# A change to a kernel

A Trainium2 kernel in raw Bass. Each change is traced through the code before it is run; then its result is given, and at the end why.

## The inputs

From the reference program:

~~~python
D_MODEL = 1024
BATCH = 1
SEQ = 256
DEPTH = 2
HEAD_DIM = 64
N_SB = 6
N_DSA = 6
N_IDX = 8
IDX_DIM = 64
TOPK_MAX = 256
N_HG = 4
HG_DK = 128
HG_DV = 64
D_FF = 4 * D_MODEL
ROPE_THETA = 500000.0
ROT_DIM = HEAD_DIM // 4
Q_BLOCK = 128
HG_CHUNK = 64
EPS = 1e-6
F_MIN = 1e-12
NEG = -1e30
W_SB = N_SB * HEAD_DIM
W_DSA = N_DSA * HEAD_DIM
W_HF = N_HG * HG_DK
W_HV = N_HG * HG_DV
IDX_SCALE = (IDX_DIM * N_IDX) ** -0.5
SPLITS = (W_SB, W_SB, W_SB,
          W_DSA, HEAD_DIM, HEAD_DIM,
          N_IDX * IDX_DIM, IDX_DIM, N_IDX,
          W_HF, W_HF, W_HV, W_HV,
          D_MODEL, D_MODEL, D_MODEL)
D_IN = sum(SPLITS)
DEPTH_2 = 1
MEM_LEN = 256
GRID_W = 64
NA_HEADS = D_MODEL // (2 * HEAD_DIM)
NA_WIN_ROWS = 8
NA_WIN_COLS = 16
DIL_PAIRS = ((128, 1), (512, 4), (2048, 16))
DIL_GROUPS = len(DIL_PAIRS)
DIL_HEADS_PER_GROUP = D_MODEL // (4 * HEAD_DIM)
DIL_HEADS = DIL_GROUPS * DIL_HEADS_PER_GROUP
DIL_BLOCK = 128
MEM_HEADS = 4
T5_BUCKETS = 32
T5_MAX_DIST = 1024
def setup_inputs(seed=0):
    out = dict(first_inputs(seed))
    for name, value in second_inputs(seed + 1).items():
        if name != "x":
            out[name + "_2"] = value
    return out
def setup_inputs(seed=0):
    import zlib
    import numpy as np
    out = dict(_drawn_inputs(seed))
    spreads = {}
    factors = {'norm_mix': 3.234,
     'qn_dsa': 5.829,
     'kn_dsa': 6.961,
     'hgrn_lb': 3.562,
     'hgrn_onorm': 4.469,
     'g_mix_2': 8.0,
     'qk_gain_2': 4.251,
     't5_table_2': 4.041,
     'g_mem_2': 8.0,
     'b_r1_2': 64.0,
     'b_r2_2': 34.768,
     'na_rpb_2': 4.558,
     'g_ffn_2': 8.0}
    for name, (base, spread) in spreads.items():
        noise = np.random.default_rng([zlib.crc32(name.encode()), seed]).standard_normal(out[name].shape)
        drawn = base * np.exp(spread * noise) if base else spread * noise
        out[name] = jnp.asarray(drawn.astype(out[name].dtype))
    for name, factor in factors.items():
        out[name] = (out[name] * factor).astype(out[name].dtype)
    return out
~~~

## The kernel

This version passes the check below. Parts that the changes do not touch are left out, as marked.

~~~python
import math
from contextlib import ExitStack
import numpy as np
import concourse.bass as bass
from concourse import mybir
F32 = mybir.dt.float32
U32 = mybir.dt.uint32
ALU = mybir.AluOpType
ACT = mybir.ActivationFunctionType
AX = mybir.AxisListType
P = 128
T = 256
NT = T // P
D = 1024
KD = D // P
# ... lines 16 to 20 left out
N_SB, N_DSA, N_IDX, N_HG, HG_DV, HG_CHUNK = 6, 6, 8, 4, 64, 64
# ... lines 22 to 38 left out
N_EXP, N_GRP, EPG = 32, 4, 8
# ... lines 40 to 42 left out
CAP = 32
QUADS = N_EXP // 4
QCH = 12
MSLOTS = 8
EXP_SLOT = (3, 0, 4, 5, 6, 7, 1, 2)
# ... lines 48 to 107 left out
        past += weights[x[0]]
    out += [("g", g) for g in range(g, 24)]
    return out
MIX = mixer_steps()
# ... lines 112 to 144 stand in the diff
    with ctx:
        ctx.enter_context(nc.allow_non_contiguous_dma(reason="parameter columns of a few KiB"))
        def sb(name, shape, dt=F32):
            return ctx.enter_context(nc.sbuf_tensor(name, shape, dt))
# ... lines 149 to 151 left out
        ring = sb("ring", [P, SLOTS, KD, 512])
        cst = sb("cst", [P, CW])
        x = sb("x", [P, NT, D])
# ... lines 155 to 157 left out
        REGION = 27584
        region = sb("region", [P, REGION])
        class Cutter:
            def __init__(self, tile, end, at=0):
                self.tile, self.end, self.at = tile, end, at
            def cut(self, *dims):
                n = math.prod(dims)
                v = self.tile[:, self.at:self.at + n]
                self.at += n
                assert self.at <= self.end, self.at
                if len(dims) == 2:
                    v = v.rearrange("p (a b) -> p a b", a=dims[0])
                elif len(dims) == 3:
                    v = v.rearrange("p (a b c) -> p a b c", a=dims[0], b=dims[1])
                return v
        c_ = Cutter(cst, CW).cut
        ident, negtri, negones = c_(P), c_(P), c_(P)
# ... lines 175 to 181 left out
        slot_no = c_(CAP)
        p_ = Cutter(par, 1160).cut
        g_mix, g_mlp = p_(DEPTH, KD), p_(DEPTH, KD)
        g_mix2, g_mem2, g_ffn2 = p_(KD), p_(KD), p_(KD)
        lbraw = p_(DEPTH, N_HG)
        qn, kn, onorm = p_(DEPTH, HD), p_(DEPTH, HD), p_(DEPTH, HD)
        qkg = p_(6, HD)
        rbias = p_(36)
        wr = p_(KD, 36)
        s_ = Cutter(small, 512).cut
# ... lines 192 to 197 stand in the diff
        ss14, sd14, r14 = s_(NT, 7), s_(NT, 7), s_(NT, 7)
        ss8, sd8, r8 = s_(8), s_(8), s_(8)
        iw = s_(NT, N_IDX)
        top8 = s_(8)
        mx = s_(3, 2, 2)
        nmax, esum, rsum = s_(3, 2), s_(3, 2), s_(3, 2)
        seg_ss, seg_sd, seg_r = s_(NT, 12), s_(NT, 12), s_(NT, 12)
        A = Cutter(region, REGION)
        sqT, skT, sv = A.cut(3, T), A.cut(3, T), A.cut(NT, 384)
        E = [Cutter(region, REGION, 1024 * j).cut(N_HG, T) for j in range(2)]
# ... lines 208 to 256 left out
        hT_flat = hT[:, :, :].rearrange("p k t -> p (k t)")
# ... lines 258 to 265 left out
            return PP[:, c // 4, T * (c % 4):T * (c % 4) + T]
        X = Cutter(region, 9216)
        xn3 = X.cut(NT, D)
        at_pick = X.at
# ... lines 270 to 278 stand in the diff
        rl = X.cut(NT, 36)
        grp = [X.cut(NT, N_GRP) for _ in range(6)]
        fine = [X.cut(NT, N_EXP) for _ in range(6)]
        one = [X.cut(NT, 1) for _ in range(12)]
        gateT = X.cut(T)
        zeros = X.cut(P)
        gain_row = X.cut(D)
        S = Cutter(region, at_put0, at_pick)
        aT = [S.cut(4, T) for _ in range(2)]
        gate = [S.cut(T) for _ in range(2)]
        sgm = [S.cut(T) for _ in range(2)]
        hm = [S.cut(T) for _ in range(4)]
# ... lines 291 to 294 left out
        na_dram = nc.dram_tensor("na_bias_rows", [GRID, NA_ROW], F32, kind="Internal").ap()
        t5_row_dram = nc.dram_tensor("t5_rows", [12, 512], F32, kind="Internal").ap()
        t5_dram = nc.dram_tensor("t5_bias_rows", [12, P, 512], F32, kind="Internal").ap()
        gate_dram = nc.dram_tensor("gate_rows", [N_EXP, T], F32, kind="Internal").ap()
        bank_full = [sem(f"bank{b}_full") for b in range(8)]
# ... lines 300 to 313 stand in the diff
             "mem_loaded kv_stored kv_loaded dense_turned dense_hT t5_loaded t5_masked t5_stored t5_copied bias_loaded seg_squared seg_sums seg_std seg_normed "
             "router_shifted router_exps gates_made gateT_ready gate_stored aT_ready sig2_ready "
             "dense_rows out_stored na_stored zeros_set gain0_loaded "
             "gain_row_loaded picks_made pick_ready put0_ready h_rows_ready overflow_known experts_up dense_step expert_chunk_used sums_done").split()]
# ... lines 318 to 335 left out
        bk = Banks(bank_full, bank_free)
# ... lines 337 to 339 left out
        def give_turns(l, name, half):
            for j in (2 * half, 2 * half + 1):
                bk.give((l, name, j))
        for l in range(DEPTH):
# ... lines 344 to 358 left out
            if l == 0:
                for g in range(DIL_G):
                    bk.give((2, "t5", g))
            for s in MIX:
                if s[0] in ("g", "rt", "z", "u", "o", "ix", "hl", "hx", "ho", "oht"):
                    bk.give((l,) + s)
                    if s[0] == "g" and s[1] % 4 == 3:
                        used((l, ("g", s[1] // 4)), (l,) + s)
                elif s[0] == "dl":
                    for hh in range(2):
                        bk.give((l, "dl", s[1], 0, hh))
# ... lines 370 to 376 stand in the diff
                if m % 4 == 3:
                    used((l, ("br", m // 4)), (l, "yh", m))
            for n in range(2):
                for i in range(NT):
                    if n and i:
                        give_turns(l, "h2T", 0)
                    bk.give((l, "wo", n, i))
# ... lines 384 to 408 left out
        for l in range(DEPTH):
            duos = []
            for u in range(dpl):
                pair, i = u // 2, u % 2
# ... lines 413 to 418 left out
        for pair in range(KD):
            for i in range(NT):
                if pair < 4:
                    m0 = 2 - 2 * i
                    segs = [(PT[:, pair, :], PT[:, 4 + pair, :], heads_of(PPi, 1024 + P * pair))]
                    bias = [[na_bias[:, 2 * pair + hh, m0:m0 + 4, :].rearrange("p m c -> p (m c)")] for hh in range(2)]
                elif pair < 6:
# ... lines 426 to 428 left out
                    bias = [[dil_rows[:, 0:2, 2 * (pair - 4) + hh, c0:c0 + T], dil_rows[:, 2, 2 * (pair - 4) + hh, c0:c0 + T]]
                            for hh in range(2)]
                else:
                    segs = [(PT[:, 14 + pair, :], PT[:, 16 + pair, :], heads_of(kvi, 256 + P * (pair - 6)))]
                    bias = [[zero_bias]] * 2
# ... lines 434 to 436 left out
        for n, c in enumerate(P_ORDER):
            for i in range(NT):
                bk.give((2, "p", c, i))
                if n == 0 and i == 0:
                    give_turns(2, "hT", 1)
            used((2, ("p", c)), (2, "p", c, 1))
            for c2 in PT_BEHIND.get(n, ()):
                bk.give((2, "pt", c2))
        for s in ATT2_STEPS:
            if s[0] == "dl":
                for part in range(len(att2.parts(s[1]))):
                    for hh in range(2):
                        bk.give((2, "dl", s[1], part, hh))
            elif s[0] == "dt":
# ... lines 451 to 470 stand in the diff
        for q in range(QUADS):
            if q == 0:
                for n in range(2):
                    bk.give_at((2, "xg", 0, n), n)
            for j in range(2):
                bk.give_at((2, "up", q, j), 2 + j)
# ... lines 477 to 501 left out
        norms = [(x, x_there[0], (0, "hT"), g_mix[:, 0, :], hR, junk_mix),
# ... lines 503 to 508 left out
        N_MIX, N_MEM, N_MLP, N_P, N_FFN = (0, 3), 1, (2, 4), 5, 6
        def load_chunk(queue, m):
            q, c = m // QCH, m % QCH
            es = slice(4 * q, 4 * q + 4)
            dst = wslot[EXP_SLOT[m % MSLOTS]].rearrange("p k n -> p (k n)").rearrange("p (e f) -> p e f", e=4)
            if c < 8:
                r0 = 256 * (c % 4)
                src = a["w1_2" if c < 4 else "w3_2"][0, es, r0:r0 + 256, :].rearrange("e (p k) n -> p e (k n)", p=P)
            else:
                r0 = P * (c - 8)
                src = a["w2_2"][0, es, r0:r0 + P, :].rearrange("e p n -> p e n")
            queue.dma_start(dst, src).then_inc(exp_arrive[m][0], 16)
        def load_expert(queue, q, ex):
            src = a[("w1_2", "w3_2", "w2_2")[q % 3]][0, bass.ds(ex, 1), :, :].rearrange("e (k p) n -> p (e k) n", p=P)
            dst = wslot[q]
            if q % 3 == 2:
                dst = dst.rearrange("p k n -> p (k n)").rearrange("p (k n) -> p k n", k=4)
            queue.dma_start(dst, src).then_inc(slot_full[q], 16)
        def load_own_chunks(queue, own):
            for m in own:
# ... lines 529 to 532 left out
                else:
                    queue.wait_ge(*bk.freed((2, "pair", KD - 1)))
# ... lines 535 to 537 left out
        def _(sp):
            sp.dma_start(x[:, :, :], a["x"].rearrange("b (i p) d -> p (b i) d", p=P)).then_inc(x_loaded, 16)
            sp.dma_start(cst[:, :], a["c_main"]).then_inc(consts_loaded, 16)
            for n, (_, l, name, r0, kt, c0, w) in enumerate(chunks):
# ... lines 542 to 546 left out
                if name == "w_br":
                    k = 0
                    for part, kk in (("w_br_sb", 3), ("w_br_dsa", 3), ("w_br_hgrn", 2)):
                        src = a[part][l, :, c0:c0 + w].rearrange("(k p) n -> p k n", p=P)
                        sp.dma_start(s[:, k:k + kk, 0:w], src).then_inc(arrive[n][0], 16)
                        k += kk
                else:
                    src = a[name][l, r0:r0 + kt * P, c0:c0 + w].rearrange("(k p) n -> p k n", p=P)
                    sp.dma_start(s[:, 0:kt, 0:w], src).then_inc(arrive[n][0], 16)
# ... lines 556 to 568 left out
            for r in range(4):
                i, n = r % 2, r // 2
                sp.wait_ge(*bk.freed((2, "y", 2 * i + n)))
                cs = slice(512 * n, 512 * n + 512)
# ... lines 573 to 577 left out
        def _(pool):
            def col(dst, src):
                pool.dma_start(dst, src.rearrange("(k p) -> p k", p=P)).then_inc(params_loaded, 16)
                n_params[0] += 16
            def row(dst, src, w):
                pool.dma_start(dst, src.unsqueeze(0).broadcast_to([P, w])).then_inc(params_loaded, 16)
# ... lines 584 to 603 left out
            for dst, name in ((wr[:, :, 0:N_GRP], "w_r1_2"), (wr[:, :, N_GRP:36], "w_r2_2")):
                pool.dma_start(dst, a[name][0].rearrange("(k p) n -> p k n", p=P)).then_inc(params_loaded, 16)
                n_params[0] += 16
            rows, cols = 15, 31
# ... lines 608 to 613 left out
            pool.dma_start(t5_dram, t5_row_dram.unsqueeze(1).broadcast_to([12, P, 512])).then_inc(t5_copied, 16)
# ... lines 615 to 622 left out
            for r in range(2):
                for h in range(NA_HEADS):
                    src = bass.AP(tensor=na_dram.tensor, offset=(h * rows + 5 - r) * cols + 15,
                                  ap=[[NA_ROW - 1, GRID], [cols, 6], [1, GRID]])
                    pool.dma_start(na_bias[64 * r:64 * r + 64, h, :, :], src).then_inc(bias_loaded, 16)
            for h in range(12):
                src = bass.AP(tensor=t5_dram.tensor, offset=h * P * 512 + 127, ap=[[511, P], [1, 384]])
                pool.dma_start(dil_bias[:, h, :], src).then_inc(bias_loaded, 16)
            pool.wait_ge(*bk.freed((2, "pair", KD - 1)))
            pool.dma_start(gain_row, a["g_ffn_2"].broadcast_to([P, D])).then_inc(gain_row_loaded, 16)
            load_own_chunks(pool, range(1, MSLOTS, 2))
            pool.wait_ge(gateT_ready, 1)
            pool.dma_start(gate_dram, gateT[0:N_EXP, :]).then_inc(gate_stored, 16)
# ... lines 636 to 639 left out
        def _(pe):
            mm, turn = nc.tensor.matmul, nc.tensor.transpose
            def bank_of(key):
                if bk.at[key][1]:
                    pe.wait_ge(*bk.before(key))
                return psum[bk.bank(key)]
            def full(ins, key):
                ins.then_inc(bank_full[bk.bank(key)], 1)
# ... lines 648 to 651 left out
            def wait_freed(keys):
                for k in keys:
                    pe.wait_ge(*bk.freed(k))
# ... lines 655 to 665 left out
            def turned(n, half):
                l, name = norms[n][2]
                wait_freed([(l, name, j) for j in (2 * half, 2 * half + 1)])
# ... lines 669 to 674 left out
            def token_major(key, w, act, i, halves=(0, 1)):
                b, cols = bank_of(key) if 0 in halves else psum[bk.bank(key)], w.shape[2]
                for k in range(4 * halves[0], 4 * halves[-1] + 4):
                    t = mm(b[:, 0:cols], act(k)[:, i * P:(i + 1) * P], w[:, k, :],
                           start=(k == 0), stop=(k == KD - 1))
                if 1 in halves:
                    full(t, key)
# ... lines 682 to 689 left out
            def h_tile(k):
# ... lines 691 to 693 left out
            def attention(at, kind, u):
                segs, i, _ = at.duos[u]
                U = at.first + u
                if kind == "dl":
                    for part, (g0, g1) in enumerate(at.parts(u)):
                        b = [bank_of((at.tag, "dl", u, part, hh)) for hh in range(2)]
                        for g in range(g0, g1):
                            q, kk, _ = segs[g]
# ... lines 702 to 730 left out
            pe.wait_ge(consts_loaded, 16)
            for l in range(DEPTH):
# ... lines 733 to 855 left out
                wait_freed([(l, "o", pr) for pr in range(3)] + [(l, "pair", pr) for pr in range(3)] +
# ... lines 857 to 869 left out
                pe.wait_ge(mix_ready, KD * (l + 1))
# ... lines 871 to 888 left out
                for kb in range(4):
                    for n in range(2):
                        w = arrived((l, ("down", kb, n)))
                        for i in range(NT):
# ... lines 893 to 902 left out
                            elif i == NT - 1:
                                t.then_inc(down_chunk_used, 1)
            for n, c in enumerate(P_ORDER):
# ... lines 906 to 911 left out
                if n in PT_BEHIND:
# ... lines 913 to 915 left out
                    for c2 in PT_BEHIND[n]:
                        b = bank_of((2, "pt", c2))
                        for j in range(2):
                            buf, col = tiles2[2 * c2 + j]
                            for i in range(NT):
                                t = turn(b[:, T * j + i * P:T * j + (i + 1) * P], buf[:, i, col:col + P], ident)
# ... lines 922 to 926 left out
            wait_freed([(2, "pair", pr) for pr in range(KD)])
            for n in range(2):
                w = arrived((2, ("wo", n)))
                for i in range(NT):
# ... lines 931 to 941 stand in the diff
            mm(b[:, 0:32], before, chosen[:, 0, :], start=True, stop=True)
            mm(b[:, 32:64], ones, chosen[:, 0, :], start=True, stop=False)
            mm(b[:, 32:64], before, chosen[:, 1, :], start=False, stop=True)
# ... lines 945 to 968 stand in the diff
                    for k in range(4):
                        for i in range(NT):
                            t = mm(b[:, P * k:P * k + P], xn3_rows[:, i, 2 * n + k // 2, k % 2, :],
                                   picks[:, i, P * q:P * q + P], start=(i == 0), stop=(i == NT - 1))
                    full(t, key)
# ... lines 974 to 980 stand in the diff
                    b = bank_of((2, "up", q, j))
                    if j == 0:
                        wait_freed([(2, "xg", q, n) for n in range(2)])
                    for c in range(4):
                        w = expert_chunk(QCH * q + 4 * j + c).rearrange("p (e k n) -> p e k n", e=4, k=2)
                        for k in range(2):
                            for e in range(4):
                                t = mm(b[32 * e:32 * e + 32, :], xg[:, 2 * c + k, 32 * e:32 * e + 32], w[:, e, k, :],
                                       start=(c == 0 and k == 0), stop=(c == 3 and k == 1))
# ... lines 990 to 995 stand in the diff
                pe.wait_ge(*bk.freed((2, "up", q, 1)))
                for k in range(4):
                    t = turn(b[:, P * k:P * k + P], quad_hid[:, P * k:P * k + P], ident)
                full(t, (2, "turn", q))
                outs = [bank_of((2, "eo", q, n)) for n in range(2)]
                wait_freed([(2, "turn", q)])
                for c in range(4):
                    w = expert_chunk(QCH * q + 8 + c).rearrange("p (e n) -> p e n", e=4)
                    for n in range(2):
                        for e in range(4):
                            t = mm(outs[n][32 * e:32 * e + 32, :], aTq[:, c, 32 * e:32 * e + 32],
                                   w[:, e, 512 * n:512 * n + 512], start=(c == 0), stop=(c == 3))
                        if c == 3:
# ... lines 1009 to 1014 stand in the diff
                        key = (2, "y", 2 * i + n)
                        b = bank_of(key) if q == 0 else psum[bk.bank(key)]
                        t = mm(b[:, :], put[:, q, P * i:P * i + P], yslot[:, 512 * n:512 * n + 512],
# ... lines 1018 to 1064 left out
        def _(act):
            A_ = nc.scalar.activation
            steps = [0]
            def link(ins):
                ins.then_inc(act_step, 1)
                steps[0] += 1
                act.wait_ge(act_step, steps[0])
            def read(key):
                act.wait_ge(*bk.full(key))
                return psum[bk.bank(key)]
            def free(ins, key):
                ins.then_inc(bank_free[bk.bank(key)], 1)
            def norm(n):
                src, there, (l, name), gain, dst, junk = norms[n]
                act.wait_ge(gain0_loaded, 16)
                if n:
                    act.wait_ge(params_loaded, n_params[0])
                for j in (0, 2):
                    b = read((l, name, j))
                    A_(dst[:, 2 * j, :], b[:, 0:T], ACT.Copy, scale=gain[:, 2 * j:2 * j + 1])
                    free(A_(dst[:, 2 * j + 1, :], b[:, T:2 * T], ACT.Copy, scale=gain[:, 2 * j + 1:2 * j + 2]), (l, name, j))
                for w in there[0] + there[1]:
                    act.wait_ge(*w)
                link(A_(junk, src[:, 0, :], ACT.Square, accum_out=ss[:, n, 0:1]))
                t = A_(junk, src[:, 1, :], ACT.Square, accum_out=ss[:, n, 1:2])
                if n in N_MLP:
                    t.then_inc(ss_ready, 1)
                else:
                    link(t)
                    A_(sd[:, n, :], ss[:, n, :], ACT.Sqrt, bias=eps_c, scale=1.0 / D).then_inc(ss_ready, 1)
            def seg_square(j):
# ... lines 1096 to 1104 left out
                src = buf[:, :, col:col + w]
                dst = (squares if j else mem_squares)[:, 0:NT * w].rearrange("p (i f) -> p i f", i=NT)
                A_(dst, src, ACT.Square).then_inc(seg_squared, 1)
            def seg_sqrt(j):
                nh = segments[j][2]
                act.wait_ge(seg_sums, j + 1)
                A_(seg_sd[:, :, 0:nh], seg_ss[:, :, 0:nh], ACT.Sqrt, bias=eps_c, scale=1.0 / HD).then_inc(seg_std, 1)
            def attention(at, kind, u):
                segs, i, _ = at.duos[u]
# ... lines 1114 to 1130 left out
            act.wait_ge(eps_set, 1)
            for l in range(DEPTH):
                norm(N_MIX[l])
                act.wait_ge(rs_ready, N_MIX[l] + 1)
# ... lines 1135 to 1148 left out
                if l == 0:
                    norm(N_MEM)
                    act.wait_ge(rs_ready, N_MEM + 1)
# ... lines 1152 to 1155 left out
                A_(sd14, ss14, ACT.Sqrt, bias=eps_c, scale=1.0 / HD).then_inc(head_std, 1)
                for i in range(NT):
                    free(A_(hv[:, i, :], read((l, "hi", i))[:, 0:T], ACT.Copy, scale=r_[i]), (l, "hi", i))
                for i in range(NT):
                    A_(hsg[i], read((l, "hg", i))[:, 0:T], ACT.Sigmoid, scale=r_[i]).then_inc(sig_ready, 1)
# ... lines 1161 to 1176 left out
                for s in MIX:
# ... lines 1178 to 1182 left out
                    elif kind == "z":
# ... lines 1184 to 1189 left out
                        A_(L, L, ACT.Ln, bias=1.0).then_inc(log1p_ready, 1)
# ... lines 1191 to 1212 left out
                    elif kind == "on":
                        act.wait_ge(o_sums, l + 1)
                        A_(sd8, ss8, ACT.Sqrt, bias=eps_c, scale=1.0 / HD).then_inc(o_std, 1)
# ... lines 1216 to 1228 left out
            act.wait_ge(rs_ready, N_P + 1)
            for n, c in enumerate(P_ORDER):
                if n % 2 == 0:
                    for i in range(NT):
                        free(A_(PP[:, i, 512 * c:512 * c + 512], read((2, "p", c, i))[:, :], ACT.Copy,
                                scale=rs[:, N_P, i:i + 1]), (2, "p", c, i))
# ... lines 1235 to 1237 left out
                        seg_sqrt(j)
                for c2 in PT_BEHIND.get(n, ()):
                    if c2 % 2 == 0:
                        src = read((2, "pt", c2))[:, :].rearrange("p (j t) -> p j t", j=2)
# ... lines 1242 to 1260 stand in the diff
                free(A_(aTq, read(key)[:, :].rearrange("p (k s) -> p k s", k=4), ACT.Copy), key)
                key = (2, "eo", q, 0)
                free(A_(yslot[:, 0:512], read(key)[:, :], ACT.Copy), key)
            act.wait_ge(overflow_known, 1)
            more = act.value_load(overflow[0:1, 0:1], min_val=0, max_val=1)
            with act.If(more > 0):
                for j in range(4):
                    act.wait_ge(dense_turned, j + 1)
                    A_(hT[:, 2 * j:2 * j + 2, :], psum[j][:, :].rearrange("p (k t) -> p k t", k=2), ACT.Copy
# ... lines 1270 to 1280 left out
        def _(dve):
            V = nc.vector
            steps = [0]
            def link(ins):
                ins.then_inc(dve_step, 1)
                steps[0] += 1
                dve.wait_ge(dve_step, steps[0])
            def read(key):
                dve.wait_ge(*bk.full(key))
                return psum[bk.bank(key)]
            def free(ins, key):
                ins.then_inc(bank_free[bk.bank(key)], 1)
            def own(key):
                dve.wait_ge(*bk.freed(key))
            def bc(ap, dims):
                return ap.broadcast_to([P] + dims)
            def norm(n):
                src, there, (l, name), gain, dst, _ = norms[n]
                dve.wait_ge(gain0_loaded, 16)
                if n:
                    dve.wait_ge(params_loaded, n_params[0])
                for j in (1, 3):
                    b = read((l, name, j))
                    V.tensor_scalar(dst[:, 2 * j, :], b[:, 0:T], gain[:, 2 * j:2 * j + 1], None, ALU.mult)
                    free(V.tensor_scalar(dst[:, 2 * j + 1, :], b[:, T:2 * T], gain[:, 2 * j + 1:2 * j + 2], None, ALU.mult),
                         (l, name, j))
                dve.wait_ge(ss_ready, n + 1)
                if n in N_MLP:
                    link(V.tensor_scalar(sd[:, n, :], ss[:, n, :], 1.0 / D, EPS, ALU.mult, ALU.add))
                link(V.reciprocal(rs[:, n, :], sd[:, n, :]))
                if n in N_MIX:
                    l = N_MIX.index(n)
                    for i in range(NT):
                        t = V.tensor_scalar(diag[:, i, :], ident, rs[:, n, i:i + 1], None, ALU.mult)
                    t.then_inc(diag_ready, 1)
                    V.tensor_scalar(rs_idx[:, l, :], rs[:, n, :], IDX_SCALE, None, ALU.mult).then_inc(rs_ready, 1)
                else:
                    V.tensor_copy(sd[:, n, :], rs[:, n, :]).then_inc(rs_ready, 1)
            def seg_sum(j):
# ... lines 1320 to 1322 left out
                src = (squares if j else mem_squares)[:, 0:NT * w].rearrange("p (i h d) -> p i h d", i=NT, h=nh)
                V.tensor_reduce(seg_ss[:, :, 0:nh], src, AX.X, ALU.add).then_inc(seg_sums, 1)
# ... lines 1325 to 1337 left out
            def attention(at, kind, u):
                segs, i, bias = at.duos[u]
                U, w, p = at.first + u, T * len(at.duos[u][0]), at.prb[(at.first + u) % 3]
                parts = at.parts(u)
                if kind == "dl":
# ... lines 1343 to 1347 left out
                    for part, (g0, g1) in enumerate(parts):
                        for hh in range(2):
# ... lines 1350 to 1353 left out
                            free(V.tensor_tensor_reduce(out=o_, in0=z, in1=bias[hh][part], scale=1.0, scalar=-3.0e38,
                                                        op0=ALU.add, op1=ALU.max,
                                                        accum_out=mx[:, U % 3, hh, part:part + 1]), key)
# ... lines 1357 to 1368 left out
            V.memset(eps_c, EPS).then_inc(eps_set, 1)
            dve.wait_ge(consts_loaded, 16)
            def lower_bounds():
                dve.wait_ge(params_loaded, n_params[0])
# ... lines 1373 to 1386 left out
            for l in range(DEPTH):
# ... lines 1388 to 1395 left out
                V.tensor_reduce(ss14, sq14, AX.X, ALU.add).then_inc(head_sums, 1)
# ... lines 1397 to 1421 left out
                V.tensor_tensor(x2, a1, a3, ALU.add).then_inc(R_ready, 1)
# ... lines 1423 to 1442 left out
                if l == 0:
                    for g in range(DIL_G):
                        key, cs = (2, "t5", g), slice(512 * g, 512 * g + 512)
                        free(V.tensor_tensor(t5_rows[:, cs], read(key)[0:4, :], t5_rows[:, cs], ALU.add), key)
                        own(key)
                        V.tensor_copy(t5_rows[:, cs], t5_rows[:, cs]).then_inc(t5_masked, 1)
                for s in MIX:
# ... lines 1450 to 1501 left out
                    elif kind == "lv":
# ... lines 1503 to 1518 left out
                        else:
                            half = HG_CHUNK >> (j - 1)
# ... lines 1521 to 1530 left out
                    elif kind == "lm":
                        j, e = s[1], E[s[1] % 2]
                        half = P if j == 0 else HG_CHUNK >> (j - 1)
# ... lines 1534 to 1539 left out
                    elif kind == "hl":
                        j, hp = s[1], s[2]
                        dst = attT[:, 2 * hp:2 * hp + 2, :, :].rearrange("p h i t -> p (h i) t")
# ... lines 1543 to 1546 left out
                    elif kind == "ho":
                        dve.wait_ge(*bk.freed(key))
                        link(V.tensor_tensor(og2, og, og, ALU.mult))
                        V.tensor_reduce(ss8, og2, AX.X, ALU.add).then_inc(o_sums, 1)
# ... lines 1551 to 1560 left out
                for m in range(KD):
# ... lines 1562 to 1571 left out
                    V.tensor_tensor(mixT[:, m, :], y[:, 0:T], y[:, 512:768], ALU.add).then_inc(mix_ready, 1)
# ... lines 1573 to 1587 left out
            dve.wait_ge(rs_ready, N_P + 1)
            link(V.memset(zero_bias, 0.0))
            for n, c in enumerate(P_ORDER):
# ... lines 1591 to 1598 left out
                if n == 5:
                    dve.wait_ge(bias_loaded, BIASES)
                    nb = na_bias.rearrange("p h m c -> p (h m) c")
                    link(V.tensor_tensor(nb, nb, bc(nawin.unsqueeze(1), [6 * NA_HEADS, GRID]), ALU.add))
                for c2 in PT_BEHIND.get(n, ()):
                    if c2 % 2 == 1:
                        src = read((2, "pt", c2))[:, :].rearrange("p (j t) -> p j t", j=2)
                        free(V.tensor_copy(PT[:, 2 * c2:2 * c2 + 2, :], src), (2, "pt", c2))
            for kind, u in ATT2_STEPS:
                attention(att2, kind, u)
            for n in range(2):
# ... lines 1610 to 1617 stand in the diff
                     (2, "router", i))
            own((2, "router", 0))
            own((2, "router", 1))
            gl, fl = rl[:, :, 0:N_GRP], rl[:, :, N_GRP:36]
            gd, fd = bc(desc[:, N_EXP - N_GRP:].unsqueeze(1), [NT, N_GRP]), bc(desc.unsqueeze(1), [NT, N_EXP])
            def top(out_, vals, down, n, mxv, tmp):
                link(V.tensor_reduce(mxv, vals, AX.X, ALU.max))
                link(V.tensor_tensor(tmp, vals, bc(mxv, [NT, n]), ALU.is_equal))
# ... lines 1626 to 1641 left out
            V.tensor_tensor(fine[4], fine[1], fine[3], ALU.add).then_inc(picks_made, 1)
# ... lines 1643 to 1648 left out
            link(V.tensor_tensor(fine[1], fine[1], bc(one[7], [NT, N_EXP]), ALU.mult))
            link(V.tensor_tensor(fine[3], fine[3], bc(one[8], [NT, N_EXP]), ALU.mult))
            link(V.tensor_tensor(fine[5], fine[1], fine[3], ALU.add))
            rk = read((2, "rank"))
            dve.wait_ge(picks_made, 1)
            link(V.scalar_tensor_tensor(out=fine[0], in0=rk[:, 0:64].rearrange("p (i e) -> p i e", i=NT), scalar=1.0,
                                        in1=fine[4], op0=ALU.add, op1=ALU.mult))
            link(V.tensor_reduce(one[10][0:1, 0, :], rk[0:1, 64:96], AX.X, ALU.max))
            free(V.tensor_scalar(overflow[0:1, 0:1], one[10][0:1, 0, :], float(CAP), None, ALU.is_gt), (2, "rank"))
# ... lines 1658 to 1694 stand in the diff
                    rows_of_quad(q + 1)
                key = (2, "eo", q, 1)
                free(V.tensor_copy(yslot[:, 512:1024], read(key)[:, :]), key)
            for r in range(4):
# ... lines 1699 to 1701 left out
                free(V.tensor_tensor(xs, psum[bk.bank(key)][:, :], xs, ALU.add), key)
            dve.wait_ge(overflow_known, 1)
            more = dve.value_load(overflow[0:1, 0:1], min_val=0, max_val=1)
            with dve.If(more > 0):
                with dve.Fori(0, ROUNDS) as it:
                    for e in range(2):
                        dve.wait_ge(gate_row[e], it * 16 + 16)
                        dve.wait_ge(dense_step, it * 2 + (e + 1))
                        for m in range(4):
# ... lines 1711 to 1713 left out
                            V.tensor_tensor(hm[2 * (m % 2)], a_, sgm[m % 2], ALU.mult).then_inc(dve_step, 1)
                            dve.wait_ge(dve_step, it * 8 + (steps[0] + g + 1))
# ... lines 1716 to 1720 left out
                dve.wait_ge(dense_step, N_EXP + 3)
# ... lines 1722 to 1736 left out
    cols.append(np.eye(P, dtype=f))
# ... lines 1738 to 1773 left out
~~~

## The check

Each version is built for the chip and then run in the instruction-level simulator with its race detector on. The run must end, and the outputs must be finite and agree with the reference within bounds. A version can fail by a data race, a semaphore race, a deadlock, NaN or inf, wrong values, a read of memory that it has not written, or a refusal by the build. The simulator fills memory that was never written with NaN and refuses most reads of bytes that still belong to an earlier tile.

## Change 1, to the kernel above

~~~diff
--- before.py
+++ after.py
@@ -112,33 +112,32 @@
 class Banks:
     def __init__(self, full, free):
         self.full_sem, self.free_sem = full, free
-        self.uses = [0] * 8
+        self.uses, self.fulls = [0] * 8, [0] * 8
         self.turn, self.long_turn = 0, 0
         self.at = {}
-    def give(self, key, long=False):
+    def give(self, key, long=False, told=True):
         if long:
             b = RING + self.long_turn % 2
             self.long_turn += 1
         else:
             b = self.turn % RING
             self.turn += 1
+        self.give_at(key, b, told)
+    def give_at(self, key, b, told=True):
         assert key not in self.at, key
-        self.at[key] = (b, self.uses[b])
+        self.at[key] = (b, self.uses[b], self.fulls[b] if told else None)
         self.uses[b] += 1
-    def give_at(self, key, b):
-        assert key not in self.at, key
-        self.at[key] = (b, self.uses[b])
-        self.uses[b] += 1
+        self.fulls[b] += told
     def bank(self, key):
         return self.at[key][0]
     def full(self, key):
-        b, u = self.at[key]
-        return self.full_sem[b], u + 1
+        b, _, f = self.at[key]
+        return self.full_sem[b], f + 1
     def freed(self, key):
-        b, u = self.at[key]
+        b, u, _ = self.at[key]
         return self.free_sem[b], u + 1
     def before(self, key):
-        b, u = self.at[key]
+        b, u, _ = self.at[key]
         return self.free_sem[b], u
 def build(nc, a, out):
     ctx = ExitStack()
@@ -192,6 +191,7 @@
         eps_c = s_(1)
         ss, sd, rs = s_(7, NT), s_(7, NT), s_(7, NT)
         rs_idx = s_(DEPTH, NT)
+        ss_ffn = s_(NT, 2)
         lb, omlb = s_(DEPTH, N_HG), s_(DEPTH, N_HG)
         lb_m, lb_s, lb_r = s_(N_HG), s_(N_HG), s_(N_HG)
         lb_e = s_(DEPTH, N_HG)
@@ -270,9 +270,8 @@
         pick = X.cut(NT, N_EXP, CAP)
         put = X.cut(QUADS, T)
         at_put0 = X.at
-        put0 = X.cut(NT, N_EXP, CAP)
-        S = Cutter(region, X.at, at_put0)
-        xg, yslot = S.cut(KD, P), S.cut(D)
+        put0 = hT_flat.rearrange("p (i e s) -> p i e s", i=NT, e=N_EXP)
+        xg, yslot = X.cut(KD, P), X.cut(D)
         quad_hid, aTq = X.cut(512), X.cut(4, P)
         X = Cutter(region, REGION, 9216)
         wslot = [ring[:, j, :, :] for j in range(SLOTS)] + [X.cut(KD, 512) for _ in range(MSLOTS - SLOTS)]
@@ -300,14 +299,14 @@
         bank_free = [sem(f"bank{b}_free") for b in range(8)]
         slot_full = [sem(f"slot{j}_full") for j in range(MSLOTS)]
         pool_slot_full = [sem(f"pool_slot{j}_full") for j in range(MSLOTS)]
-        (down_chunk_used, consts_loaded, x_loaded, params_loaded, eps_set, act_step, dve_step, ss_ready,
+        (down_chunk_used, consts_loaded, x_loaded, params_loaded, eps_set, act_step, dve_step, ss_ready, ffn_squared, ffn_summed,
          rs_ready, diag_ready, log1p_ready, sp_ready, sba_ready, head_sums, head_std, R_ready, sig_ready, f_ready,
          logf_ready, level_exponents, level_exps, level_ready, o_sums, o_std, og_ready, rel_used, rowmax_ready,
          exps_ready, probs_ready, probsT_used, gates_ready, mix_ready, hid_ready, lb_shifted, lb_exps,
          mem_loaded, kv_stored, kv_loaded, dense_turned, dense_hT, t5_loaded, t5_masked, t5_stored, t5_copied, bias_loaded, seg_squared, seg_sums, seg_std, seg_normed,
          router_shifted, router_exps, gates_made, gateT_ready, gate_stored, aT_ready, sig2_ready,
          dense_rows, out_stored, na_stored, zeros_set, gain0_loaded, gain_row_loaded, picks_made, pick_ready, put0_ready, h_rows_ready, overflow_known, experts_up, dense_step, expert_chunk_used, sums_done) = [sem(n) for n in (
-             "down_chunk_used consts_loaded x_loaded params_loaded eps_set act_step dve_step ss_ready "
+             "down_chunk_used consts_loaded x_loaded params_loaded eps_set act_step dve_step ss_ready ffn_squared ffn_summed "
              "rs_ready diag_ready log1p_ready sp_ready sba_ready head_sums head_std R_ready sig_ready f_ready "
              "logf_ready level_exponents level_exps level_ready o_sums o_std og_ready rel_used rowmax_ready "
              "exps_ready probs_ready probsT_used gates_ready mix_ready hid_ready lb_shifted lb_exps "
@@ -370,7 +369,7 @@
                 elif s[0] == "dt":
                     bk.give((l, "dt", s[1], 0))
                 elif s[0] == "dp" and s[1] % 2 == 0:
-                    bk.give((l, "pair", s[1] // 2), long=True)
+                    bk.give((l, "pair", s[1] // 2), long=True, told=False)
             for m in range(KD):
                 bk.give((l, "yab", m))
                 bk.give((l, "yh", m))
@@ -451,20 +450,20 @@
                 for g in range(len(duos2[s[1]][0])):
                     bk.give((2, "dt", s[1], g))
             elif s[0] == "dp" and s[1] % 2 == 0:
-                bk.give((2, "pair", s[1] // 2), long=True)
+                bk.give((2, "pair", s[1] // 2), long=True, told=False)
         for n in range(2):
             for i in range(NT):
                 if n and i:
                     give_turns(2, "h2T", 0)
                 bk.give((2, "wo", n, i))
             used((2, ("wo", n)), (2, "wo", n, 1))
-        give_turns(2, "h2T", 1)
         for i in range(NT):
             bk.give((2, "router", i))
+        give_turns(2, "h2T", 1)
         bk.give((2, "rank"))
-        bk.give((2, "gateT"))
+        bk.give_at((2, "gateT"), 7)
         for j in range(4):
-            bk.give((2, "put", j))
+            bk.give_at((2, "put", j), 4 + j)
         for r in range(4):
             bk.give_at((2, "y", r), 4 + r)
         exp_last, n_used = [], 0
@@ -931,11 +930,13 @@
                     if n and i:
                         turn_half(N_FFN, 0)
                     token_major((2, "wo", n, i), w, oT2, i)
+            turned(N_FFN, 0)
+            for i in range(NT):
+                token_major((2, "router", i), wr, h_tile, i, (0,))
             turn_half(N_FFN, 1)
-            turned(N_FFN, 0)
             turned(N_FFN, 1)
             for i in range(NT):
-                token_major((2, "router", i), wr, h_tile, i)
+                token_major((2, "router", i), wr, h_tile, i, (1,))
             before, ones = sbmask[:, 0:P], sbmask[:, P:2 * P]
             pe.wait_ge(picks_made, 1)
             b, chosen = bank_of((2, "rank")), fine[4]
@@ -945,24 +946,26 @@
             mm(b[:, 64:96], ones, chosen[:, 0, :], start=True, stop=False)
             t = mm(b[:, 64:96], ones, chosen[:, 1, :], start=False, stop=True)
             full(t, (2, "rank"))
-            pe.wait_ge(gates_made, 1)
-            b = bank_of((2, "gateT"))
-            for i in range(NT):
-                t = turn(b[0:N_EXP, i * P:(i + 1) * P], fine[2][:, i, :], ident)
-            full(t, (2, "gateT"))
-            pe.wait_ge(put0_ready, 1)
-            rows = put0.rearrange("p i e s -> p i (e s)")
-            for j in range(4):
-                b = bank_of((2, "put", j))
-                for h in range(2):
-                    for i in range(NT):
-                        t = turn(b[:, T * h + P * i:T * h + P * i + P], rows[:, i, P * (2 * j + h):P * (2 * j + h) + P],
-                                 ident)
-                full(t, (2, "put", j))
             pe.wait_ge(h_rows_ready, 2)
             picks = pick.rearrange("p i e s -> p i (e s)")
             xn3_rows = xn3.rearrange("p i (c m k) -> p i c k m", c=4, k=2)
+            def turn_tables():
+                pe.wait_ge(gates_made, 1)
+                b = bank_of((2, "gateT"))
+                for i in range(NT):
+                    t = turn(b[0:N_EXP, i * P:(i + 1) * P], fine[2][:, i, :], ident)
+                full(t, (2, "gateT"))
+                pe.wait_ge(put0_ready, 1)
+                rows = put0.rearrange("p i e s -> p i (e s)")
+                for j in range(4):
+                    b = bank_of((2, "put", j))
+                    for h in range(2):
+                        for i in range(NT):
+                            t = turn(b[:, T * h + P * i:T * h + P * i + P],
+                                     rows[:, i, P * (2 * j + h):P * (2 * j + h) + P], ident)
+                    full(t, (2, "put", j))
             def gather(q):
+                pe.wait_ge(pick_ready, 1 if q < 2 else 2)
                 for n in range(2):
                     key = (2, "xg", q, n)
                     b = bank_of(key)
@@ -974,7 +977,6 @@
             def expert_chunk(m):
                 pe.wait_ge(*exp_arrive[m])
                 return wslot[EXP_SLOT[m % MSLOTS]].rearrange("p k n -> p (k n)")
-            wait_freed([(2, "put", j) for j in range(4)])
             gather(0)
             for q in range(QUADS):
                 for j in range(2):
@@ -990,6 +992,8 @@
                         if c < 3:
                             t.then_inc(expert_chunk_used, 1)
                     full(t, (2, "up", q, j))
+                    if q == 0 and j == 0:
+                        turn_tables()
                 if q + 1 < QUADS:
                     gather(q + 1)
                 b = bank_of((2, "turn", q))
@@ -1009,6 +1013,8 @@
                             full(t, (2, "eo", q, n))
                     if c < 3:
                         t.then_inc(expert_chunk_used, 1)
+                if q == 0:
+                    wait_freed([(2, "put", j) for j in range(4)])
                 for n in range(2):
                     pe.wait_ge(*bk.freed((2, "eo", q, n)))
                     for i in range(NT):
@@ -1242,19 +1248,36 @@
                         free(A_(PT[:, 2 * c2:2 * c2 + 2, :], src, ACT.Copy), (2, "pt", c2))
             for kind, u in ATT2_STEPS:
                 attention(att2, kind, u)
-            norm(N_FFN)
+            src, there, _, gain, dst, _ = norms[N_FFN]
+            def ffn_rows(j):
+                b = read((2, "h2T", j))
+                A_(dst[:, 2 * j, :], b[:, 0:T], ACT.Copy, scale=gain[:, 2 * j:2 * j + 1])
+                free(A_(dst[:, 2 * j + 1, :], b[:, T:2 * T], ACT.Copy, scale=gain[:, 2 * j + 1:2 * j + 2]), (2, "h2T", j))
+            for half in range(2):
+                for i in range(NT):
+                    if half and i:
+                        ffn_rows(0)
+                    act.wait_ge(*there[half][i])
+                    cs = slice(512 * half, 512 * half + 512)
+                    A_(xn3[:, i, cs], src[:, i, cs], ACT.Square, accum_out=ss_ffn[:, i, half:half + 1]
+                       ).then_inc(ffn_squared, 1)
+            ffn_rows(2)
+            act.wait_ge(ffn_summed, 1)
+            A_(sd[:, N_FFN, :], ss[:, N_FFN, :], ACT.Sqrt, bias=eps_c, scale=1.0 / D).then_inc(ss_ready, 1)
             act.wait_ge(router_shifted, 1)
             A_(grp[1], grp[1], ACT.Exp)
             A_(one[4], one[4], ACT.Exp).then_inc(router_exps, 1)
-            for j in range(0, 4, 2):
-                key = (2, "put", j)
-                free(A_(put[:, 2 * j:2 * j + 2, :], read(key)[:, :].rearrange("p (e t) -> p e t", e=2), ACT.Copy), key)
             def rows_of_quad(q):
                 key = (2, "xg", q, 0)
                 free(A_(xg[:, 0:4, :], read(key)[:, :].rearrange("p (k s) -> p k s", k=4), ACT.Copy), key)
             rows_of_quad(0)
             for q in range(QUADS):
                 A_(quad_hid, read((2, "up", q, 0))[:, :], ACT.Sigmoid).then_inc(experts_up, 1)
+                if q == 0:
+                    for j in range(0, 4, 2):
+                        key = (2, "put", j)
+                        free(A_(put[:, 2 * j:2 * j + 2, :], read(key)[:, :].rearrange("p (e t) -> p e t", e=2), ACT.Copy),
+                             key)
                 if q + 1 < QUADS:
                     rows_of_quad(q + 1)
                 key = (2, "turn", q)
@@ -1610,8 +1633,26 @@
                 for i in range(NT):
                     xs = x[:, i, 512 * n:512 * n + 512]
                     free(V.tensor_tensor(xs, read((2, "wo", n, i))[:, :], xs, ALU.add), (2, "wo", n, i))
-            norm(N_FFN)
-            dve.wait_ge(rs_ready, N_FFN + 1)
+                    if n and not i:
+                        _, _, _, gain, dst, _ = norms[N_FFN]
+                        b = read((2, "h2T", 1))
+                        V.tensor_scalar(dst[:, 2, :], b[:, 0:T], gain[:, 2:3], None, ALU.mult)
+                        free(V.tensor_scalar(dst[:, 3, :], b[:, T:2 * T], gain[:, 3:4], None, ALU.mult), (2, "h2T", 1))
+            _, _, _, gain, dst, _ = norms[N_FFN]
+            def ffn_rows(j):
+                b = read((2, "h2T", j))
+                V.tensor_scalar(dst[:, 2 * j, :], b[:, 0:T], gain[:, 2 * j:2 * j + 1], None, ALU.mult)
+                free(V.tensor_scalar(dst[:, 2 * j + 1, :], b[:, T:2 * T], gain[:, 2 * j + 1:2 * j + 2], None, ALU.mult),
+                     (2, "h2T", j))
+            ffn_rows(3)
+            dve.wait_ge(ffn_squared, 2 * NT)
+            V.tensor_reduce(ss[:, N_FFN, :], ss_ffn, AX.X, ALU.add).then_inc(ffn_summed, 1)
+            dve.wait_ge(ss_ready, N_FFN + 1)
+            link(V.reciprocal(rs[:, N_FFN, :], sd[:, N_FFN, :]))
+            dve.wait_ge(gain_row_loaded, 16)
+            for i in range(NT):
+                V.scalar_tensor_tensor(out=xn3[:, i, :], in0=x[:, i, :], scalar=rs[:, N_FFN, i:i + 1], in1=gain_row,
+                                       op0=ALU.mult, op1=ALU.mult).then_inc(h_rows_ready, 1)
             for i in range(NT):
                 free(V.scalar_tensor_tensor(out=rl[:, i, :], in0=read((2, "router", i))[:, 0:36],
                                             scalar=rs[:, N_FFN, i:i + 1], in1=rbias, op0=ALU.mult, op1=ALU.add),
@@ -1658,37 +1699,36 @@
             own((2, "rank"))
             V.tensor_copy(overflow[0:1, 1:2], overflow[0:1, 0:1]).then_inc(overflow_known, 1)
             link(V.tensor_scalar(fine[0], fine[0], -1.0, None, ALU.add))
+            for e0, e1 in ((0, 8), (8, N_EXP)):
+                for i in range(NT):
+                    t = V.tensor_tensor(pick[:, i, e0:e1], bc(slot_no.unsqueeze(1), [e1 - e0, CAP]),
+                                        bc(fine[0][:, i, e0:e1].unsqueeze(2), [e1 - e0, CAP]), ALU.is_equal)
+                t.then_inc(pick_ready, 1)
             V.scalar_tensor_tensor(out=fine[2], in0=fine[0], scalar=float(CAP), in1=fine[5], op0=ALU.is_ge,
                                    op1=ALU.mult).then_inc(gates_made, 1)
             V.memset(zeros, 0.0).then_inc(zeros_set, 1)
-            for i in range(NT):
-                t = V.tensor_tensor(pick[:, i], bc(slot_no.unsqueeze(1), [N_EXP, CAP]),
-                                    bc(fine[0][:, i, :].unsqueeze(2), [N_EXP, CAP]), ALU.is_equal)
-            t.then_inc(pick_ready, 1)
-            dve.wait_ge(gain_row_loaded, 16)
-            for i in range(NT):
-                V.scalar_tensor_tensor(out=xn3[:, i, :], in0=x[:, i, :], scalar=rs[:, N_FFN, i:i + 1], in1=gain_row,
-                                       op0=ALU.mult, op1=ALU.mult).then_inc(h_rows_ready, 1)
-            dve.wait_ge(pick_ready, 1)
-            for i in range(NT):
-                t = V.tensor_tensor(put0[:, i], pick[:, i], bc(fine[5][:, i, :].unsqueeze(2), [N_EXP, CAP]), ALU.mult)
-            t.then_inc(put0_ready, 1)
-            t = V.tensor_copy(gateT[0:N_EXP, :], read((2, "gateT"))[0:N_EXP, 0:T])
-            free(t, (2, "gateT"))
-            own((2, "gateT"))
-            V.tensor_copy(gateT[N_EXP:N_EXP + 1, 0:8], gateT[0:1, 0:8]).then_inc(gateT_ready, 1)
-            for j in range(1, 4, 2):
-                key = (2, "put", j)
-                free(V.tensor_copy(put[:, 2 * j:2 * j + 2, :], read(key)[:, :].rearrange("p (e t) -> p e t", e=2)), key)
             def rows_of_quad(q):
                 key = (2, "xg", q, 1)
                 free(V.tensor_copy(xg[:, 4:8, :], read(key)[:, :].rearrange("p (k s) -> p k s", k=4)), key)
             rows_of_quad(0)
+            dve.wait_ge(pick_ready, 2)
+            for i in range(NT):
+                t = V.tensor_tensor(put0[:, i], pick[:, i], bc(fine[5][:, i, :].unsqueeze(2), [N_EXP, CAP]), ALU.mult)
+            t.then_inc(put0_ready, 1)
             for q in range(QUADS):
                 dve.wait_ge(experts_up, q + 1)
                 key = (2, "up", q, 0)
                 free(V.tensor_tensor(quad_hid, psum[bk.bank(key)][:, :], quad_hid, ALU.mult), key)
                 own(key)
+                if q == 0:
+                    t = V.tensor_copy(gateT[0:N_EXP, :], read((2, "gateT"))[0:N_EXP, 0:T])
+                    free(t, (2, "gateT"))
+                    own((2, "gateT"))
+                    V.tensor_copy(gateT[N_EXP:N_EXP + 1, 0:8], gateT[0:1, 0:8]).then_inc(gateT_ready, 1)
+                    for j in range(1, 4, 2):
+                        key = (2, "put", j)
+                        free(V.tensor_copy(put[:, 2 * j:2 * j + 2, :],
+                                           read(key)[:, :].rearrange("p (e t) -> p e t", e=2)), key)
                 key = (2, "up", q, 1)
                 free(V.tensor_tensor(quad_hid, read(key)[:, :], quad_hid, ALU.mult), key)
                 if q + 1 < QUADS:
~~~

### Trace

1. Hunks in order.
- `Banks`: a third field, a count of fulls per bank; `told=False` for "pair".
- `ss_ffn = s_(NT, 2)` is new.
- `put0` moves to `hT_flat`; `xg` and `yslot` take its old place.
- New semaphores: `ffn_squared`, `ffn_summed`.
- Turn order: routers before h2T half 1; gateT at bank 7, puts at banks 4 to 7.
- PE: router split in halves; gateT and put transposes become `turn_tables` after up(0,0); `gather` waits on `pick_ready`; the put wait moves to before the first y.
- ACT and DVE: `norm(N_FFN)` is opened up; `xn3` rows move earlier; pick comes in two parts; gateT and put copies move into q == 0.

2. `Banks`. For keys that are told in one bank, f equals the number of earlier told keys, so `full` returns f + 1. Ring banks have only told keys, so the numbers stay u + 1. The long banks are `RING + long_turn % 2`; two long banks among eight give ring 0-5 and long 6-7. Could gateT at bank 7 wait for the wrong value? It is the first told key there: full >= 1, put 3 full >= 2; put 2 in bank 6 full >= 1. This is right if PE raises no full for "pair"; those lines are left out. A `read` of a pair key would fail on `None + 1`, and none is printed. `bank_of` still uses index 1, the use count.

3. Space. `ss_ffn` adds 4 floats; the printed cuts of `small` total about 279 of 512. `put0` needs 2·32·32 = 2048, and `hT_flat` is 8·256 = 2048. X: xn3 to 2048, pick to 4096, put to 6144, xg to 7168, yslot to 8192, quad_hid to 8704, aTq to 9216. The assert against 9216 is met exactly.

4. Ring turns at the tail: wo00, wo01, wo10, h2T0, h2T1, wo11, then router0, router1, h2T2, h2T3, rank. With a ring of six, router0 reuses wo00's bank, router1 wo01's, h2T2 wo10's, h2T3 h2T0's, rank h2T1's. PE issues in that order: `turned(N_FFN, 0)`, router k 0..3, `turn_half(N_FFN, 1)`, router k 4..7. The half-open router groups have banks of their own, so the h2T transposes clear none of their written bits; the Trainium skill's PSUM page limits that clearing to the one bank. `start` falls on k = 0 and `stop` on k = 7, and `full` only in the second half.

5. Is there a cycle in the wo phase? PE: wo10, then h2T0 and h2T1, then wo11. DVE adds wo10, then reads h2T1, then takes wo11. ACT squares (0,0), (0,1), (1,0), runs `ffn_rows(0)`, then waits for the last add. No one waits on later work of PE. `ffn_rows(2)` and `ffn_rows(3)` follow `turn_half(1)`, whose `turned` wait on h2T0 and h2T1 is met earlier. The chain ends without a loop.

6. Squares. Four ACTs write separate quarters of `xn3` and separate columns of `ss_ffn`. DVE waits `ffn_squared` >= 4, reduces [P,2,2] to [P,2], and raises `ffn_summed`; ACT takes the Sqrt and raises `ss_ready` to 7, which DVE awaits as N_FFN + 1. The reciprocal is linked before `rs` is used. The removed `rs_ready` rise had its only printed waiter removed too.

7. DVE reads `x` for the rows of `xn3`; is the wo11 add, on the same engine, ordered before? The Vector page of the Trainium skill says a same-engine read after write needs a semaphore. `ffn_squared` >= 4 needs ACT's last square, behind `act.wait_ge(*there[half][i])`; read as the freed count of that wo bank, this orders the add. The same wait orders ACT's squares before DVE's rows in `xn3`. The list `there` itself is left out.

8. ACT now writes region 0..2048 while PE still runs wo01, wo10 and wo11 from `oT2`. Does `oT2` lie there? A left-out passage ends in `return PP[:, c // 4, ...]`, which may be its accessor, and the offset of PP in the region is not printed. An overlap would be a race, but no printed line shows one. This stays open.

9. Gain row: Pool loads it just after the last pair is freed, before its own chunks, so moving DVE's `gain_row_loaded` wait earlier creates no cycle.

10. Pick. Experts 0..7 raise `pick_ready` to 1, experts 8..31 to 2. `gather(q)` reads columns 128q..128q+127, experts 4q..4q+3, so q = 0 and 1 need only the first part, q = 2 to 7 the second. All rises come from the in-order DVE queue. The broadcast shapes [8,32] and [24,32] match. `fine[0]` is linked before.

11. `put0` in hT. If the router's operand is hT, DVE's write follows read(router), which follows PE's last matmul on it; matmuls complete in program order by the TensorE page. Earlier ACT writes are ordered through `turned`. PE reads `put0` after `put0_ready`; the dense path's ACT write to hT comes after `dense_turned`.

12. First quad. PE: gather(0), up(0,0), then `turn_tables`. DVE: pick, gates, `rows_of_quad(0)`, put0, then waits for experts_up. PE's wait on `put0_ready` needs only gather(0). Put 3 in bank 7 waits for gateT freed: DVE frees it after experts_up = 1 (ACT's sigmoid of the already full up(0,0)). ACT then reads put 0 and 2, DVE put 1 and 3. PE goes on to up(0,1). Pool's `gateT_ready` wait comes after its chunks 1, 3, 5 and 7 are queued; up(0,0) needs chunks 0..3. No cycle.

13. xg reuse: ACT's `rows_of_quad(1)` waits for xg(1,0) full, which PE raises after up(0,1). Before the first y, `wait_freed` covers all four puts, so both the `put` tiles and banks 4-7 are ready. y's bank use follows put in the give order.

14. No fault appears in the printed lines. The riskiest new access is the square into `xn3` during wo, which only the left-out layout can close; next is `put0` in hT, closed by the router's full. Removed waits have replacements or are no longer needed, and the counts agree. The forecast is a pass, with the open placement as the main doubt; a data race would be the failure.

Verdict before the run: it passes the check (chance of passing: 66 in 100).

### Result

The version passed the check. It also gave the right result on a Trainium2 chip.

## Why change 1 passed

A near version failed with a data race:

~~~text
RaceCondition: Single-core race (core 0)
WRITE(region) without proper synchronization with prior op WRITE(region) which is Activation instruction #485, but this WRITE is only synchronized with Activation instructions through #484.
Prior Instruction I-7299 : ACT Activation wait:S[bank0_full]>=85 out=[dt.float32@region_set+6144:[[27584, 128], [1, 512]]] in=[dt.float32@bank0_set:[[512, 128], [1, 512]], 0, 1, 0] func=ActivationFunctionType.Copy  update:S[bank0_free]++1
[cut]
~~~

From that version to this one (the hunks that bear on the fault; 4 others are left out):

~~~diff
--- before.py
+++ after.py
@@ -272,7 +271,6 @@
         put = X.cut(QUADS, T)
         at_put0 = X.at
-        put0 = X.cut(NT, N_EXP, CAP)
-        S = Cutter(region, X.at, at_put0)
-        xg, yslot = S.cut(KD, P), S.cut(D)
+        put0 = hT_flat.rearrange("p (i e s) -> p i e s", i=NT, e=N_EXP)
+        xg, yslot = X.cut(KD, P), X.cut(D)
         quad_hid, aTq = X.cut(512), X.cut(4, P)
         X = Cutter(region, REGION, 9216)
~~~

The place most likely to break is `put0`. Change 1 lets `gather(0)` and `rows_of_quad(0)` run before `put0` is made, so DVE writes `put0` while `xg` holds the first quad's rows. The line that keeps this right is `put0 = hT_flat.rearrange("p (i e s) -> p i e s", i=NT, e=N_EXP)`, with `xg, yslot = X.cut(KD, P), X.cut(D)`: the two no longer share bytes.

In the near version `S = Cutter(region, X.at, at_put0)` placed `xg` at `put0`'s start. `at_put0` is 2048 + 2048 + 2048 = 6144. The message's prior write is an ACT Copy of 512 columns from bank 0 to `region_set+6144`, which is `xg[:, 0:4, :]` read from `(2, "xg", 0, 0)`. The later write is not named; it is likely DVE's `put0[:, 0]`, which no wait orders after that ACT copy. The rule, that writes by two different engines to the same bytes need an ordering wait, comes from the message. A wait alone would still leave `put0` written over rows that `up(0, 1)`, which PE runs after `turn_tables`, reads (not run).

The kernel before the change had the same overlap, but `wait_freed([(2, "put", j) for j in range(4)])` stood before `gather(0)`, so `xg` was written only after `put0` had been transposed and the copies freed.

The trace in hindsight. Step 3 decides it: its sums put `xg` at 6144 to 7168 and `put0` in 2048 floats of `hT_flat`, and they recount correctly. Step 12 has the new order, `rows_of_quad(0)` and then `put0`, but the trace never says that this order would be fatal under the old overlap. Step 11 closes the other side, the reuse of `hT`. Step 2 took the split of ring and long banks, and PE raising no full for "pair", from left-out lines; step 7 rested on the unseen `there`, step 8 on the unseen place of `oT2`, and step 11 on the unseen router operand. The pass settles step 8's doubt for the simulator, and the correct chip run agrees.

To carry over. When a change moves a producer later, past the first writes of a buffer cut over the same bytes, check that the removed wait was not the only thing that let the two share space, or that they now have separate storage.
